# A change to a kernel

A Trainium2 kernel in raw Bass. Each change is traced through the code before it is run; then its result is given, and at the end why.

## The inputs

From the reference program:

~~~python
D_MODEL = 1024
BATCH = 1
SEQ = 512
DEPTH = 2
SWA_Q_HEADS = 8
SWA_KV_HEADS = 2
SWA_HEAD_DIM = 64
WINDOW = 128
ROT_DIM = SWA_HEAD_DIM // 4
ROPE_THETA = 500000.0
GDN_HEADS = 4
GDN_HEAD_DIM = 128
CONV_K = 4
GDN_CHUNK = 64
RET_HEADS = 4
RET_QK_DIM = 256
RET_V_DIM = 512
RET_CHUNK = 128
XPOS_THETA = 10000.0
N_GROUPS = 4
EXPERTS_PER_GROUP = 8
N_EXPERTS = N_GROUPS * EXPERTS_PER_GROUP
TOP_K = 2
D_EXPERT = 512
MOE_BLOCK = 128
EPS = 1e-6
SWA_Q_W = SWA_Q_HEADS * SWA_HEAD_DIM
SWA_KV_W = SWA_KV_HEADS * SWA_HEAD_DIM
GDN_W = GDN_HEADS * GDN_HEAD_DIM
EVEN_SPLITS = (SWA_Q_W, SWA_KV_W, SWA_KV_W, 3 * GDN_W, GDN_W, GDN_HEADS, GDN_HEADS)
EVEN_IN = SWA_Q_W + 2 * SWA_KV_W + 4 * GDN_W + 2 * GDN_HEADS
EVEN_MIX = SWA_Q_W + GDN_W
RET_QK_W = RET_HEADS * RET_QK_DIM
RET_V_W = RET_HEADS * RET_V_DIM
ODD_SPLITS = (RET_QK_W, RET_QK_W, RET_V_W, RET_V_W)
ODD_IN = 2 * RET_QK_W + 2 * RET_V_W
ODD_MIX = RET_V_W
kernel_name = 'hybrid_swa_gdn_retention_hmoe'
def setup_inputs(seed: int = 0) -> dict:
    key = jax.random.key(seed)
    ks = jax.random.split(key, 24)
    f32 = jnp.float32
    n_even = (DEPTH + 1) // 2
    n_odd = DEPTH // 2
    def normal(k, shape, scale):
        return jax.random.normal(k, shape, f32) * scale
    def gain(k, shape):
        return 1.0 + 0.02 * jax.random.normal(k, shape, f32)
    dt = jnp.exp(jax.random.uniform(ks[5], (n_even, GDN_HEADS), f32, np.log(1e-3), np.log(1e-1)))
    return {
        'x': normal(ks[0], (BATCH, SEQ, D_MODEL), 1.0),
        'ln_mix_even': gain(ks[1], (n_even, D_MODEL)),
        'w_in_even': normal(ks[2], (n_even, D_MODEL, EVEN_IN), D_MODEL ** -0.5),
        'conv_w_even': normal(ks[3], (n_even, CONV_K, 3 * GDN_W), CONV_K ** -0.5),
        'a_log_even': jnp.log(jax.random.uniform(ks[4], (n_even, GDN_HEADS), f32, 1.0, 16.0)),
        'dt_bias_even': dt + jnp.log(-jnp.expm1(-dt)),
        'q_gain_even': gain(ks[6], (n_even, SWA_HEAD_DIM)),
        'k_gain_even': gain(ks[7], (n_even, SWA_HEAD_DIM)),
        'sinks_even': normal(ks[8], (n_even, SWA_Q_HEADS), 1.0),
        'gdn_gain_even': gain(ks[9], (n_even, GDN_HEAD_DIM)),
        'w_out_even': normal(ks[10], (n_even, EVEN_MIX, D_MODEL), EVEN_MIX ** -0.5),
        'ln_mix_odd': gain(ks[11], (n_odd, D_MODEL)),
        'w_in_odd': normal(ks[12], (n_odd, D_MODEL, ODD_IN), D_MODEL ** -0.5),
        'w_out_odd': normal(ks[13], (n_odd, ODD_MIX, D_MODEL), ODD_MIX ** -0.5),
        'ln_ffn': gain(ks[14], (DEPTH, D_MODEL)),
        'w_router_group': normal(ks[15], (DEPTH, D_MODEL, N_GROUPS), D_MODEL ** -0.5),
        'b_router_group': normal(ks[16], (DEPTH, N_GROUPS), 0.01),
        'w_router_expert': normal(ks[17], (DEPTH, D_MODEL, N_EXPERTS), D_MODEL ** -0.5),
        'b_router_expert': normal(ks[18], (DEPTH, N_EXPERTS), 0.01),
        'w_gate': normal(ks[19], (DEPTH, N_EXPERTS, D_MODEL, D_EXPERT), D_MODEL ** -0.5),
        'w_up': normal(ks[20], (DEPTH, N_EXPERTS, D_MODEL, D_EXPERT), D_MODEL ** -0.5),
        'w_down': normal(ks[21], (DEPTH, N_EXPERTS, D_EXPERT, D_MODEL), D_EXPERT ** -0.5),
    }
def setup_inputs(seed=0):
    import zlib
    import numpy as np
    out = dict(_drawn_inputs(seed))
    spreads = {}
    factors = {'k_gain_even': 2.751}
    for name, (base, spread) in spreads.items():
        noise = np.random.default_rng([zlib.crc32(name.encode()), seed]).standard_normal(out[name].shape)
        drawn = base * np.exp(spread * noise) if base else spread * noise
        out[name] = jnp.asarray(drawn.astype(out[name].dtype))
    for name, factor in factors.items():
        out[name] = (out[name] * factor).astype(out[name].dtype)
    return out
~~~

## The kernel

This version passes the check below. Parts that the changes do not touch are left out, as marked.

~~~python
from contextlib import ExitStack
import numpy as np
import concourse.bass as bass
from concourse import mybir
F32 = mybir.dt.float32
F32R = mybir.dt.float32r
I32 = mybir.dt.int32
ALU = mybir.AluOpType
ACT = mybir.ActivationFunctionType
AX = mybir.AxisListType.X
P = 128
D = 1024
SEQ = 512
NT = SEQ // P
KT = D // P
EPS = 1e-6
BIG = 1e30
RING = 6
SLOT = 4096
AH, AKV, ADH = 8, 2, 64
AQK = AH + AKV
GH, GD, CONV, CH = 4, 128, 4, 128
LEVELS = 7
HB = CH // 2
RH, RQ, RV = 4, 256, 512
NG, EPG, NE, DE = 4, 8, 32, 512
# ... lines 27 to 47 left out
    half = ADH // 8
# ... lines 49 to 64 left out
def columns(tables):
    at, n = {}, 0
    for name, a in tables.items():
        at[name] = (n, n + a.shape[1])
        n += a.shape[1]
    return at, n
def program(nc, x, ln_mix_even, w_in_even, conv_w_even, a_log_even, dt_bias_even, q_gain_even, k_gain_even,
            sinks_even, gdn_gain_even, w_out_even, ln_mix_odd, w_in_odd, w_out_odd, ln_ffn,
            w_router_group, b_router_group, w_router_expert, b_router_expert, w_gate, w_up, w_down,
            const_even, const_odd, out, upto=4):
# ... lines 75 to 81 stand in the diff
            return ctx.enter_context(nc.sbuf_tensor(name, shape, dt))
        def sem(name):
            return ctx.enter_context(nc.semaphore(name))
        def sb_twin(name, shape):
            at = -(-nc.sbuf_base // 32) * 32
            t = sb(name, shape)
            return t, nc.alloc_sbuf_tensor_at(name + "_r", shape, F32R, offset=at)
        ring, ring_r = sb_twin("ring", [P, RING, SLOT])
        X = sb("X", [P, NT, D])
# ... lines 91 to 97 stand in the diff
        WR = sb("WR", [P, KT, NR])
        br = sb("br", [P, NR])
        gcol = sb("gcol", [P, 2, KT])
# ... lines 101 to 104 left out
        PB = [ctx.enter_context(nc.psum_tensor(f"bank{i}", [P, 512], F32)) for i in range(8)]
# ... lines 106 to 108 left out
        ident, ones = const("ident"), const("ones")
        HTU = ring_r[:, 1, :].rearrange("p (k n) -> p k n", k=KT)
        HTU0 = ring_r[:, 4, :].rearrange("p (k n) -> p k n", k=KT)
        WU0 = ring_r[:, 5, :]
        WU = [ring_r[:, 5, :], ring_r[:, 0, :]]
# ... lines 114 to 126 left out
        def slot_of(c):
            return ring[:, c % RING, :]
# ... lines 129 to 134 left out
        c_q = len(chunks)
# ... lines 136 to 148 left out
        c_moe = [len(chunks)]
# ... lines 150 to 160 left out
        odd_order = [("qk", 0)]
        for h in range(RH):
            odd_order += [("v", h), ("z", h)] + ([("qk", h + 1)] if h < RH - 1 else []) + [("out", h)]
        odd_at = {}
        RAW = RING // 2
# ... lines 166 to 170 left out
        c_moe.append(len(chunks))
        for i in range(NE // 2):
            chunks += [[None]] * 6
# ... lines 174 to 181 stand in the diff
        ss_done, rstd_done, xn_done, tr_done, tr_out_a, tr_out_d = (sem(s) for s in (
            "ss_done", "rstd_done", "xn_done", "tr_done", "tr_out_a", "tr_out_d"))
        act_step, dve_step, pool_step = sem("act_step"), sem("dve_step"), sem("pool_step")
        S = {}
        def sg(name):
            if name not in S:
                S[name] = sem(name)
            return S[name]
        class Steps:
            def __init__(self, eng, s):
                self.eng, self.sem, self.n = eng, s, 0
            def __call__(self, ins):
                ins.then_inc(self.sem, 1)
                self.n += 1
            def wait(self):
                self.eng.wait_ge(self.sem, self.n)
            def then(self, ins):
                self(ins)
                self.wait()
# ... lines 201 to 210 stand in the diff
            for t in range(NT):
                square_act(act, ph, t)
# ... lines 213 to 226 stand in the diff
                    pool.wait_ge(*(moe_wait(0, "routed", 1) if ph == 2 else (xn_done, NT * (ph // 2 + 1))))
# ... lines 228 to 266 stand in the diff
        qk_gain, sink_b, alog_b, dtb_b, gdn_gain = prm[:, 0:640], prm[:, 640:648], prm[:, 648:652], prm[:, 652:656], prm[:, 656:784]
        smalls = s_(400)
# ... lines 269 to 287 left out
        G_STAGES = dict(g_by_dve=("g_pre", "g_one", "g_gates", "g_left"), g_by_act=("g_exp", "g_ln"))
        def g_stage(name):
# ... lines 290 to 296 stand in the diff
            return c_q, WUQ, slice((i - 2) * SLOT // 4, (i - 1) * SLOT // 4)
        def split_kvq_act(act, i):
# ... lines 299 to 309 stand in the diff
            if n >= 4 * GH:
                return
            h, i = n // 4, n % 4
            c = gdn_at[h]
            act.wait_ge(w_landed[c % RING], landed(c))
# ... lines 315 to 318 left out
            act.copy(gdn_part(WU0, n), gdn_part(slot_of(c), n)).then_inc(sg("e_upper"), 1)
        def split_gdn_pool(pool, n):
            c = gdn_at[n // 4]
            pool.wait_ge(sg("e_upper"), E_GDN + n + 1)
            pool.tensor_tensor(gdn_part(ring_r[:, c % RING, :], n), gdn_part(slot_of(c), n), gdn_part(WU0, n).bitcast(F32), ALU.subtract).then_inc(sg("e_lower"), 1)
        def oute_part(i):
            return c_oute + i // 4, slice(i % 4 * SLOT // 4, (i % 4 + 1) * SLOT // 4)
        def split_oute_act(act, i):
            c, a = oute_part(i)
            act.wait_ge(sg("d_z"), GH)
            act.wait_ge(w_landed[c % RING], landed(c))
            act.copy(ring_r[:, 4 + i // 4, a], slot_of(c)[:, a]).then_inc(sg("e_upper"), 1)
# ... lines 331 to 347 stand in the diff
            pe.wait_ge(sg("a_proj_out"), 8)
            for n in range(5):
# ... lines 350 to 352 left out
            for t in range(NT):
# ... lines 354 to 358 left out
                pe.transpose(PB[6][:, t * P:(t + 1) * P], QKv[:, t, 512:640], ident).then_inc(sg("a_qt"), 1)
# ... lines 360 to 395 left out
        def attn_act(act, step):
# ... lines 397 to 425 left out
            for t in range(NT):
# ... lines 427 to 433 left out
                for hp in range(4):
                    act.wait_ge(sg("a_pt"), 4 * t + hp + 1)
                    o = PT[:, 2 * hp:2 * hp + 2, w]
                    act.copy(o, PB[4 + hp % 2][:, :].rearrange("p (h n) -> p h n", h=2)[:, :, w]).then_inc(sg("a_pt_out"), 1)
# ... lines 438 to 441 left out
        def attn_pool(pool, step):
            pool.wait_ge(sg("a_sums"), 1)
            step.then(pool.tensor_scalar(a_rs, a_ss, 1.0 / ADH, EPS, ALU.mult, ALU.add))
# ... lines 445 to 450 stand in the diff
            step.then(dve.tensor_tensor(gv(g_raw), A1[:, :, 768:772], bh(dtb_b), ALU.add))
            step.then(dve.tensor_scalar(g_val, g_raw, -1.0, None, ALU.mult))
# ... lines 453 to 455 left out
            dve.tensor_scalar(g_e, g_e, 1.0, None, ALU.add).then_inc(sg("g_by_dve"), 1)
# ... lines 457 to 467 left out
            dve.tensor_reduce(a_ss.rearrange("p (t h) -> p t h", t=NT), sq_tmp.rearrange("p t (h d) -> p t h d", d=ADH), AX, ALU.add).then_inc(sg("a_sums"), 1)
# ... lines 469 to 498 left out
            for t in range(NT):
# ... lines 500 to 518 left out
                dve.tensor_tensor(XN[:, t, 0:512].rearrange("p (h d) -> p h d", h=AH), PB[6][:, :].rearrange("p (h d) -> p h d", h=AH),
                                  a_rec[:, :, None].to_broadcast([P, AH, ADH]), ALU.mult).then_inc(sg("a_y"), 1)
# ... lines 521 to 527 left out
        def g_left_bank(eng, n):
            eng.wait_ge(*((sg("d_zs"), n // 4 + 1) if n % 4 == 3 else (sg("d_x"), 3 * (n // 4) + n % 4 + 1)))
        def gproj_pe(pe, n):
            if n >= 4 * GH:
# ... lines 532 to 538 stand in the diff
                mm = split_mm(pe, g_bank(n)[:, :], [a[:, k, :] for a in w], (HTU0[:, k, :], HT_r[:, k, :]), k == 0, k == KT - 1)
            mm.then_inc(sg("d_z" if s == 3 else "d_proj"), 1)
        def gproj_act(act, n):
# ... lines 542 to 544 left out
            if s < 3:
# ... lines 546 to 550 left out
                act.copy(xc[:, s, 3:515], g_bank(n)[:, :]).then_inc(sg("d_x"), 1)
# ... lines 552 to 607 left out
        def sq(bank, r, t, n=0):
            return bank[r, (n * NT + t) * HB:(n * NT + t + 1) * HB]
        def gdn_pe(pe):
# ... lines 611 to 639 left out
            def kk(h):
# ... lines 641 to 734 left out
        def gdn_act(act, step):
# ... lines 736 to 749 left out
            def scaled(h):
# ... lines 751 to 754 left out
                for t in range(NT):
# ... lines 756 to 760 left out
                    last = act.activation(H.vb[:, t, :], vT[:, t * P:(t + 1) * P], ACT.Copy, scale=vb_scale[:, b])
# ... lines 762 to 783 left out
            def out_squares(h):
                H = heads[h]
                act.wait_ge(sg("d_o_out"), nth(h, NT - 1, NT))
                for t in range(NT):
                    last = act.activation(H.e_dec[:, t, :], H.og[:, t, :], ACT.Square, accum_out=H.o_ss[:, t:t + 1])
# ... lines 789 to 838 left out
        def gdn_dve(dve, step):
# ... lines 840 to 864 left out
                dve.tensor_tensor(ring_r[:, c % RING, a], slot_of(c)[:, a], ring_r[:, 4 + i // 4, a].bitcast(F32), ALU.subtract).then_inc(sg("e_lower"), 1)
# ... lines 866 to 871 left out
            def products(h):
# ... lines 873 to 875 left out
                def within(b):
                    kk = (H.A, H.B)[b][:, :].rearrange("p (t s n) -> p t s n", t=2, s=2)
                    for r in HALVES:
                        step(dve.tensor_tensor(H.Ec[r, 2 * b:2 * b + 2, :], kk[r, :, 1, r], H.e_dec[r, 2 * b:2 * b + 2, r], ALU.mult))
                def across(b):
                    kk = (H.A, H.B)[b][:, :].rearrange("p (t s n) -> p t s n", t=2, s=2)
# ... lines 882 to 987 left out
        def oute_pe(pe):
            pe.wait_ge(sg("d_y"), GH)
# ... lines 990 to 996 left out
            for n in range(8):
# ... lines 998 to 1001 left out
                router_pe(pe, 0, n)
                for g in range(2):
# ... lines 1004 to 1010 stand in the diff
            router_pe(pe, 0, 8)
        def oute_act(act):
            for n in range(8):
                t, g = n // 2, n % 2
                act.wait_ge(sg("m_tr"), n + 1)
                act.copy(YTU[:, 4 * g:4 * g + 4, t * P:(t + 1) * P], PB[n % 4][:, :].rearrange("p (k q) -> p k q", k=4)).then_inc(sg("m_tr_a"), 1)
        def oute_dve(dve):
            for n in range(8):
                t, g = n // 2, n % 2
                at = (slice(None), slice(4 * g, 4 * g + 4), slice(t * P, (t + 1) * P))
                dve.wait_ge(sg("m_tr_a"), n + 1)
                dve.tensor_tensor(YTL[at], PB[n % 4][:, :].rearrange("p (k q) -> p k q", k=4), YTU[at].bitcast(F32), ALU.subtract).then_inc(sg("m_tr_d"), 1)
            router_gain(dve, 0)
            for n in range(8):
# ... lines 1025 to 1027 left out
                dve.tensor_tensor(xs, xs, PB[4 + n % 2][:, :], ALU.add).then_inc(resid, 1)
# ... lines 1029 to 1031 left out
        PAIRS = NE // 2
# ... lines 1033 to 1069 left out
        def moe_wait(l, name, value):
            if by := route_of(name):
                return sg(by), l * len(ROUTE[by]) + ROUTE[by].index(name) + value
            return moe_sem(l, name), value + l * PER_LAYER.get(name, 0)
# ... lines 1074 to 1152 left out
            dve.tensor_tensor(WR[:, :, :], WR[:, :, :], gcol[:, l, :, None].to_broadcast([P, KT, NR]), ALU.mult).then_inc(moe_sem(l, "gain"), 1)
# ... lines 1154 to 1185 left out
        def route_dve(dve, l, step):
# ... lines 1187 to 1213 left out
            dve.tensor_tensor(MM, M1, M2, ALU.add).then_inc(ms("masks"), 1)
# ... lines 1215 to 1219 left out
        def gates_dve(dve, l, step):
            ms = lambda n: moe_sem(l, n)
            mw = lambda n, v: moe_wait(l, n, v)
# ... lines 1223 to 1230 left out
            step(dve.tensor_tensor(GG, M1, M2, ALU.add))
            step.then(dve.tensor_reduce(cnt_f, PB[5][:, NT * NE:(NT + 1) * NE], AX, ALU.max))
# ... lines 1233 to 1238 stand in the diff
        def one(e):
            return slice(e, e + 1) if isinstance(e, int) else bass.ds(e, 1)
# ... lines 1241 to 1277 left out
        def comb_mm(pe, bank, m, b):
            t, half = m // 2, m % 2
            for i, part in enumerate((YU, YL)):
                mm = pe.matmul(bank[:, :], OT[b][:, t * P:(t + 1) * P], part[:, half * 512:(half + 1) * 512], start=(i == 0), stop=(i == 1))
            return mm
        def y_upper(act, half):
            return act.copy(YU[:, half * 512:(half + 1) * 512], BY[half][:, :])
        def y_lower(dve, half):
            o = (slice(None), slice(half * 512, (half + 1) * 512))
            return dve.tensor_tensor(YL[o], BY[half][:, :], YU[o].bitcast(F32), ALU.subtract)
        def hidden_mul(dve, b):
# ... lines 1289 to 1295 stand in the diff
        def w_two(l, q, k):
            return [slot_of(c_moe[l] + q + u).rearrange("p (k n) -> p k n", k=k) for u in range(2)]
        def pairs_loop(eng, pair):
# ... lines 1299 to 1305 left out
        def is_at(i, n):
            return isinstance(i, int) and i == n
        def experts_pe(pe, l):
            ms = lambda n: moe_sem(l, n)
            mw = lambda n, v: moe_wait(l, n, v)
            last = PAIRS - 1
# ... lines 1312 to 1316 left out
            def up(i):
                for u in range(2):
                    pe.wait_ge(*w_need(l, 2 + u, i))
                hidden_mm(pe, BU, range(2), w_two(l, 2, KT)).then_inc(ms("up"), 1)
# ... lines 1321 to 1333 left out
            def combine(i, b, ms_):
                for m in ms_:
# ... lines 1336 to 1344 stand in the diff
                    if is_at(i, 0):
                        pe.wait_ge(*mw("xn_lower", NT))
                if not is_at(i, 0):
# ... lines 1348 to 1425 left out
        def experts_act(act, l, step):
            ms = lambda n: moe_sem(l, n)
            mw = lambda n, v: moe_wait(l, n, v)
            last = PAIRS - 1
            def x_gathered(i, half):
                act.wait_ge(*mw("gat", 2 * i + half + 1))
                act.copy(XG[:, half * 512:(half + 1) * 512], BX[half][:, :]).then_inc(ms("xg"), 1)
            def slot_gates(i, b):
                act.wait_ge(*mw("ot", i + 1))
                if not (is_at(i, 0) or is_at(i, 1)):
                    act.wait_ge(*mw("comb", 8 * i - 8))
# ... lines 1437 to 1442 stand in the diff
                    y_upper(act, half).then_inc(ms("y_upper"), 1)
            def pair(i, b):
                more = not is_at(i, last)
# ... lines 1446 to 1450 left out
                act.copy(HHT, BH[:, :]).then_inc(ms("ht_out"), 1)
# ... lines 1452 to 1476 left out
        def experts_dve(dve, l, step):
            ms = lambda n: moe_sem(l, n)
            mw = lambda n, v: moe_wait(l, n, v)
            last = PAIRS - 1
            pair_slots = const("slot")[:, None, None, :].to_broadcast([P, NT, 2, SLOTS])
            by_pair = lambda a: a.rearrange("p t (u s) -> p t u s", u=2)
            def of_pair(a, i):
                cols = a[:, :, slice(2 * i, 2 * i + 2) if isinstance(i, int) else bass.ds(2 * i, 2)]
# ... lines 1485 to 1492 left out
            def hidden(i, b):
                dve.wait_ge(*mw("sil", i + 1))
                dve.wait_ge(*mw("gs_out", i + 1))
                dve.wait_ge(*mw("up", i + 1))
# ... lines 1497 to 1509 stand in the diff
                        add(i, m)
            def pair(i, b):
                more = not is_at(i, last)
# ... lines 1513 to 1539 left out
            with dve.If(n_most < SLOTS + 1):
                for m in range(8):
                    add(last, m)
# ... lines 1543 to 1550 stand in the diff
                dve.wait_ge(*mw("added", 8 * PAIRS))
                with dve.Fori(1, SEQ // SLOTS) as b:
                    dve.tensor_scalar(POSM, POSM, -float(SLOTS), None, ALU.add).then_inc(ms("v_pos"), 1)
                    dve.wait_ge(ms("v_pos"), b)
                    alone(dve)
                    with dve.Fori(0, PAIRS) as i:
# ... lines 1557 to 1571 left out
                        for m in range(8):
                            ins = dve.tensor_tensor(x_part(m), x_part(m), PB[m][:, :], ALU.add)
                        ins.then_inc(over_done(l, "v_added"), 1)
# ... lines 1575 to 1585 stand in the diff
                c = c_moe[l] + q
                sp.wait_ge(*(released[c - RING] if is_at(i, 0) else freed(l, q, i)))
                src = mats[q // 2].rearrange("e (p k) n -> p e (k n)", p=P)[:, one(2 * i + q % 2), :]
                sp.dma_start(slot_of(c), src.rearrange("p e n -> p (e n)"), max_dma_last_dim=4096).then_inc(w_landed[c % RING], 16)
# ... lines 1590 to 1594 left out
        def overflow_sp(sp, l):
            ms = lambda n: moe_sem(l, n)
            mw = lambda n, v: moe_wait(l, n, v)
            sp.wait_ge(*mw("routed", 1))
            n_most = sp.value_load(cnt[0:1, 0:1], min_val=0, max_val=SEQ)
            with sp.If(n_most > SLOTS):
                sp.wait_ge(*mw("y", NE))
                with sp.Fori(1, SEQ // SLOTS) as b:
                    with sp.Fori(0, PAIRS) as i:
                        n = (b - 1) * PAIRS + i
                        for q, name in enumerate(("v_g0", "v_g1", "v_u0", "v_u1", "v_y0", "v_y1")):
                            src = (w_gate[l], w_up[l], w_down[l])[q // 2].rearrange("e (p k) n -> p e (k n)", p=P)[:, bass.ds(2 * i + q % 2, 1), :]
                            sp.dma_start(w_over(l), src.rearrange("p e n -> p (e n)"), max_dma_last_dim=4096).then_inc(ms("v_w"), 16)
                            sp.wait_ge(*over_wait(l, name, n))
# ... lines 1609 to 1623 left out
        VO = XN[:, 0:2, :].rearrange("p a (b n) -> p (a b) n", b=2)
        ZS = XN[:, 2:4, :].rearrange("p a (b n) -> p (a b) n", b=2)
# ... lines 1626 to 1647 stand in the diff
        left = [(sg(a), b) for a, b in left]
        def ret_qk_pe(pe, h):
            j, c, w = odd_chunk("qk", h)
            w = [a.rearrange("p (k s n) -> p k s n", k=KT, s=2) for a in w]
            for s in range(2):
                for par in range(2):
                    if h:
                        pe.wait_ge(sg("r_o_out"), NT * (h - 1) + 2 * s + par + 1)
# ... lines 1656 to 1661 stand in the diff
            ret_qk_pe(pe, 0)
            for h in range(RH):
                j, c, w = odd_chunk("v", h)
                w = [a.rearrange("p (k n) -> p k n", k=KT) for a in w]
                for t in range(NT):
# ... lines 1667 to 1670 left out
                    for k in range(KT):
                        if t == 0:
                            pe.wait_ge(sg("r_lower"), 4 * j + k // 2 + 1)
# ... lines 1674 to 1747 left out
        def ret_act(act, step):
            act.wait_ge(odd_in, 16)
            at = lambda name, h: odd_at[name, h][0]
# ... lines 1751 to 1756 left out
            for h in range(RH):
                split_act(act, at("z", h))
                for t in range(NT):
                    act.wait_ge(sg("r_v"), NT * h + t + 1)
                    act.copy(VO[:, t, :], PB[4 + t % 2][:, :]).then_inc(sg("r_v_out"), 1)
                z_out(h, 0)
                split_act(act, at("qk", h + 1) if h < RH - 1 else at("out", h))
                for t in range(NT):
                    act.wait_ge(sg("r_o"), NT * h + t + 1)
                    step.then(act.activation(OY[:, t, :], PB[t][:, :], ACT.Square, accum_out=r_ss[:, t:t + 1]))
                    act.copy(OY[:, t, :], PB[t][:, :]).then_inc(sg("r_o_out"), 1)
# ... lines 1768 to 1775 left out
                if h < RH - 1:
                    split_act(act, at("v", h + 1))
# ... lines 1778 to 1791 stand in the diff
            def rotate(h, which):
                for s, R in which:
# ... lines 1794 to 1801 left out
                    dve.tensor_tensor(R[:, 1, :], rtmp[2], rtmp[3], ALU.add).then_inc(sg("r_rot"), 1)
                    step.wait()
                    dve.wait_ge(sg("r_rot"), 2 * h + s + 1)
            def yt_lower(h, t):
                dve.wait_ge(sg("r_yt"), NT * h + t + 1)
                dve.tensor_tensor(YTl[:, t], PB[6 + t % 2][:, :].rearrange("p (j q) -> p j q", j=4), YTr[:, t].bitcast(F32), ALU.subtract).then_inc(sg("r_ytl"), 1)
# ... lines 1808 to 1853 left out
        stored = sem("stored")
        R_END = (0, R_EVEN, R_MOE0, R_ODD, R_MOE1)[upto]
        block = ctx.enter_context(nc.Block())
# ... lines 1857 to 1865 stand in the diff
                    sp.wait_ge(sg("d_qd"), GH)
                elif c == gdn_at[1]:
                    sp.wait_ge(sg("a_proj"), 8)
                elif c >= RING:
                    sp.wait_ge(*released[c - RING])
                for dst, src in chunks[c]:
                    sp.dma_start(dst(slot_of(c)), src).then_inc(w_landed[c % RING], 16)
# ... lines 1873 to 1883 stand in the diff
                overflow_sp(sp, 1)
            for t in range(NT):
                sp.wait_ge(resid, R_END - NT + t + 1 if upto == 4 else R_END)
                sp.dma_start(out[0].rearrange("(t p) d -> p t d", p=P)[:, t, :], X[:, t, :]).then_inc(stored, 16)
            sp.wait_ge(stored, 16 * NT)
        @block.gpsimd
# ... lines 1890 to 1899 stand in the diff
                             (alog_b, a_log_even[0:1, :].to_broadcast([P, GH])),
                             (dtb_b, dt_bias_even[0:1, :].to_broadcast([P, GH])),
                             (gdn_gain, gdn_gain_even[0:1, :].to_broadcast([P, GD]))):
                pool.dma_start(dst, src).then_inc(params_in, 16)
            pool.dma_start(cwr[0:48, :], conv_w_even[0].rearrange("i (c n) -> (i c) n", n=P)).then_inc(params_in, 16)
            if upto > 1:
                route_pool(pool, 0)
            if upto > 1:
                pool.dma_start(gcol[:, :, :], ln_ffn.rearrange("l (p k) -> p l k", p=P)).then_inc(gcol_in, 16)
# ... lines 1909 to 1911 left out
            for n in range(4, 4 * GH):
                split_gdn_pool(pool, n)
# ... lines 1914 to 1929 stand in the diff
        @block.scalar
# ... lines 1931 to 1937 stand in the diff
            gdn_act(act, step)
            oute_act(act)
            for l in range(2):
                if upto > 2 * l + 1:
                    router_act(act, l)
# ... lines 1943 to 1959 stand in the diff
            for l in range(2):
                if upto > 2 * l + 1:
# ... lines 1962 to 1968 stand in the diff
            norm_pe(pe, 0)
            attn_pe(pe)
# ... lines 1971 to 1998 left out
~~~

## The check

Each version is built for the chip and then run in the instruction-level simulator with its race detector on. The run must end, and the outputs must be finite and agree with the reference within bounds. A version can fail by a data race, a semaphore race, a deadlock, NaN or inf, wrong values, a read of memory that it has not written, or a refusal by the build. The simulator fills memory that was never written with NaN and refuses most reads of bytes that still belong to an earlier tile.

## Change 1, to the kernel above

~~~diff
--- before.py
+++ after.py
@@ -75,7 +75,7 @@
     tab_even, tab_odd = constants()
     ce, n_even = columns(tab_even)
     co, n_odd = columns(tab_odd)
-    gains = {0: ln_mix_even[0:1, :], 2: ln_mix_odd[0:1, :]}
+    gains = (ln_mix_even, ln_mix_odd)
     ctx = ExitStack()
     with ctx:
         def sb(name, shape, dt=F32):
@@ -91,7 +91,7 @@
         XN, XN_r = sb_twin("XN", [P, NT, D])
         HT, HT_r = sb_twin("HT", [P, KT, SEQ])
         CE = sb("CE", [P, n_even])
-        gainB = sb("gainB", [P, D])
+        gmix = sb("gmix", [P, 2, KT])
         sumsq = sb("sumsq", [P, NT])
         rstd = sb("rstd", [P, NT])
         mhalf = sb("mhalf", [P, 64])
@@ -174,8 +174,8 @@
         def landed(c):
             return 16 * sum(len(chunks[d]) for d in range(c % RING, c + 1, RING))
         w_landed = [sem(f"w_landed{s}") for s in range(RING)]
-        x_in, consts_in, params_in, odd_in, gain_in, router_in, gcol_in = (sem(s) for s in (
-            "x_in", "consts_in", "params_in", "odd_in", "gain_in", "router_in", "gcol_in"))
+        ident_in, consts_in, params_in, odd_in, gain_in, router_in, gcol_in = (sem(s) for s in (
+            "ident_in", "consts_in", "params_in", "odd_in", "gain_in", "router_in", "gcol_in"))
         mhalf_set = sem("mhalf_set")
         turns = sem("turns")
         resid = sem("resid")
@@ -201,10 +201,11 @@
         def alone(eng):
             eng.sem_inc(turns, 1)
         R_EVEN, R_MOE0, R_ODD, R_MOE1 = 8, 12, 12 + 32, 12 + 32 + 4
-        TR_OUT = (0, 8, 12, 20, 24)
+        TR_OUT = (0, 16, 20, 36, 40)
+        NORM_BANKS = {0: ((0, 1, 2, 3), (0, 1, 2, 3)), 2: ((6, 7, 0, 1), (2, 3, 4, 5))}
         def x_wait(eng, ph, t):
             if ph == 0:
-                eng.wait_ge(x_in if t < 2 else sg("x_in_late"), 16)
+                eng.wait_ge(sg(f"x_in{t}"), 16)
             else:
                 eng.wait_ge(resid, [0, 2 * (t + 1), R_EVEN + t + 1, R_ODD - 8 + 2 * (t + 1)][ph])
         def norm_act(act, ph):
@@ -213,14 +214,19 @@
         def square_act(act, ph, t):
             x_wait(act, ph, t)
             act.activation(XN[:, t, :], X[:, t, :], ACT.Square, accum_out=sumsq[:, t:t + 1]).then_inc(ss_done, 1)
-        def norm_act_out(act, ph, after=lambda n: None):
-            if ph:
-                act.wait_ge(*moe_wait(0, "y", NE))
-            for n in range(8):
-                t, kk = n // 2, n % 2
-                act.wait_ge(tr_done, 8 * ph + n + 1)
-                act.copy((HTU if ph else HTU0)[:, 4 * kk:4 * kk + 4, t * P:(t + 1) * P], PB[n % 4][:, :].rearrange("p (k q) -> p k q", k=4)).then_inc(tr_out_a, 1)
-                after(n)
+        def norm_at(ph, q, k):
+            cols = (slice(None), k, slice(2 * q * P, 2 * (q + 1) * P))
+            bank = PB[NORM_BANKS[ph][q][k // 2]][:, (k % 2) * 2 * P:(k % 2 + 1) * 2 * P]
+            return cols, bank, gmix[:, ph // 2, k:k + 1]
+        def norm_act_out(act, ph, q):
+            if q == 0:
+                act.wait_ge(gain_in, 32)
+                if ph:
+                    act.wait_ge(*moe_wait(0, "y", NE))
+            for k in range(KT):
+                at, bank, gain = norm_at(ph, q, k)
+                act.wait_ge(tr_done, 8 * ph + 4 * q + k // 2 + 1)
+                act.activation((HTU if ph else HTU0)[at], bank, ACT.Copy, scale=gain).then_inc(tr_out_a, 1)
         def norm_pool(pool, ph, step, tiles=range(NT)):
             for t in tiles:
                 if ph and t == 0:
@@ -228,39 +234,32 @@
                 pool.wait_ge(ss_done, NT * ph + t + 1)
                 step.then(pool.tensor_scalar(rstd[:, t:t + 1], sumsq[:, t:t + 1], 1.0 / D, EPS, ALU.mult, ALU.add))
                 pool.tensor_tensor(rstd[:, t:t + 1], rstd[:, t:t + 1], mhalf[:, 0:1], ALU.pow).then_inc(rstd_done, 1)
-        def gain_pool(pool, ph):
-            if ph:
-                pool.wait_ge(xn_done, NT)
-            pool.dma_start(gainB[:, :], gains[ph].to_broadcast([P, D])).then_inc(gain_in, 16)
+        def gain_pool(pool):
+            for i in range(2):
+                pool.dma_start(gmix[:, i, :], gains[i][0].rearrange("(p k) -> p k", p=P)).then_inc(gain_in, 16)
+        def rstd_diag(t):
+            return XN[:, t, 0:P]
         def norm_dve(dve, ph, t):
-            if t < 0 or ph >= upto:
-                return
+            if ph == 0 and t == 0:
+                dve.wait_ge(ident_in, 16)
+                dve.wait_ge(gain_in, 32)
             dve.wait_ge(rstd_done, NT * ph + t + 1)
-            dve.wait_ge(gain_in, 16 * (ph // 2 + 1))
-            x_wait(dve, ph, t)
-            dve.scalar_tensor_tensor(XN[:, t, :].rearrange("p (a c) -> p c a", a=2), X[:, t, :].rearrange("p (c a) -> p c a", a=2),
-                                     rstd[:, t:t + 1], gainB[:, :].rearrange("p (c a) -> p c a", a=2),
-                                     ALU.mult, ALU.mult).then_inc(xn_done, 1)
-        def norm_dve_out(dve, ph):
-            for n in range(8):
-                t, kk = n // 2, n % 2
-                dve.wait_ge(tr_out_a, TR_OUT[ph] + n + 1)
-                at = (slice(None), slice(4 * kk, 4 * kk + 4), slice(t * P, (t + 1) * P))
-                dve.tensor_tensor(HT_r[at], PB[n % 4][:, :].rearrange("p (k q) -> p k q", k=4), (HTU if ph else HTU0)[at].bitcast(F32), ALU.subtract).then_inc(tr_out_d, 1)
+            dve.tensor_scalar(rstd_diag(t), ident, rstd[:, t:t + 1], None, ALU.mult).then_inc(xn_done, 1)
+        def norm_dve_out(dve, ph, q, ks):
+            for k in ks:
+                at, bank, gain = norm_at(ph, q, k)
+                dve.wait_ge(tr_out_a, TR_OUT[ph] + KT * q + k + 1)
+                dve.scalar_tensor_tensor(HT_r[at], bank, gain, (HTU if ph else HTU0)[at].bitcast(F32), ALU.mult, ALU.subtract).then_inc(tr_out_d, 1)
         def norm_pe(pe, ph):
-            if ph == 0:
-                pe.wait_ge(consts_in, 16)
-            for n in range(8):
-                t, kk = n // 2, n % 2
+            for t in range(NT):
+                q, half = t // 2, t % 2
                 pe.wait_ge(xn_done, NT * (ph // 2) + t + 1)
-                if n >= 4:
-                    pe.wait_ge(tr_out_d, TR_OUT[ph] + n - 3)
-                for j in range(4):
-                    k = 4 * kk + j
-                    mm = pe.transpose(PB[n % 4][:, j * P:(j + 1) * P], XN[:, t, (k % 2) * 512 + k // 2:(k % 2 + 1) * 512:4], ident)
-                mm.then_inc(tr_done, 1)
-            pe.wait_ge(tr_out_a, TR_OUT[ph + 1])
-            pe.wait_ge(tr_out_d, TR_OUT[ph + 1])
+                for k in range(KT):
+                    if ph == 0 and t == 2 and k % 2 == 0:
+                        pe.wait_ge(tr_out_d, k + 2)
+                    mm = pe.matmul(norm_at(ph, q, k)[1][:, half * P:(half + 1) * P], X[:, t, k:D:KT], rstd_diag(t), start=True, stop=True)
+                    if half and k % 2:
+                        mm.then_inc(tr_done, 1)
         s_ = Carve(SCR, SCR_N)
         prm = s_(640 + 8 + 4 + 4 + 128)
         cwr, cw = s_(128), s_(48)
@@ -290,7 +289,7 @@
             by = next(k for k, v in G_STAGES.items() if name in v)
             return sg(by), G_STAGES[by].index(name) + 1
         WUQ = ring_r[:, 3, :]
-        E_GDN, E_OUT = 6, 6 + 4 * GH
+        E_GDN, E_OUT, E_KVQ = 6, 6 + 4 * GH, 6
         def kvq_part(i):
             if i < 2:
                 return c_kv, WU0, slice(i * KT * 132, (i + 1) * KT * 132)
@@ -299,11 +298,10 @@
             c, up, a = kvq_part(i)
             act.wait_ge(w_landed[c], landed(c))
             act.copy(up[:, a], slot_of(c)[:, a]).then_inc(sg("e_upper"), 1)
-        def split_kvq_pool(pool):
-            for i in range(6):
-                c, up, a = kvq_part(i)
-                pool.wait_ge(sg("e_upper"), i + 1)
-                pool.tensor_tensor(ring_r[:, c, a], slot_of(c)[:, a], up[:, a].bitcast(F32), ALU.subtract).then_inc(sg("e_lower"), 1)
+        def split_kvq_dve(dve, i):
+            c, up, a = kvq_part(i)
+            dve.wait_ge(sg("e_upper"), i + 1)
+            dve.tensor_tensor(ring_r[:, c, a], slot_of(c)[:, a], up[:, a].bitcast(F32), ALU.subtract).then_inc(sg("kvq_lower"), 1)
         def gdn_part(a, n):
             return a.rearrange("p (k s n) -> p k s n", k=KT, s=4)[:, :, n % 4, :]
         def split_gdn_act(act, n):
@@ -331,17 +329,21 @@
         def attn_pe(pe):
             for n in range(8):
                 c, t = (c_kv, n) if n < 4 else (c_q, n - 4)
+                if n in (0, 2):
+                    pe.wait_ge(tr_out_d, KT * (n // 2 + 1))
                 if n >= 4:
                     pe.wait_ge(sg("a_proj_out"), n - 3)
                 width = 264 if n < 4 else 512
                 w = [a[:, 0:KT * width].rearrange("p (k n) -> p k n", k=KT) for a in (WU0 if n < 4 else WUQ, ring_r[:, c, :])]
                 for k in range(KT):
                     if n % 4 == 0 and k % 2 == 0:
-                        pe.wait_ge(sg("e_lower"), 1 + k // 4 if n == 0 else 3 + k // 2)
+                        pe.wait_ge(sg("kvq_lower"), 1 + k // 4 if n == 0 else 3 + k // 2)
                     mm = split_mm(pe, PB[4 + n % 4][:, 0:width], [a[:, k, t * P:(t + 1) * P] for a in (HTU0, HT_r)], [a[:, k, :] for a in w], k == 0, k == KT - 1)
                 mm.then_inc(sg("a_proj"), 1)
             pe.wait_ge(*g_stage("g_gates"))
             pe.wait_ge(params_in, PARAMS)
+            pe.wait_ge(consts_in, 16)
+            pe.wait_ge(ident_in, 16)
             pe.transpose(PB[2][:, 0:48], cwr[0:48, :], ident[0:48, 0:48]).then_inc(sg("d_cw"), 1)
             pe.matmul(PB[0][:, 0:16], const("cum"), g_val, start=True, stop=True)
             pe.matmul(PB[1][:, 0:16], const("chunk"), g_val, start=True, stop=True).then_inc(sg("g_cum"), 1)
@@ -445,6 +447,7 @@
             pool.tensor_tensor(a_rs, a_rs, mhalf[:, 0:40], ALU.pow).then_inc(sg("a_rstd"), 1)
         def attn_dve(dve, step):
             dve.wait_ge(params_in, PARAMS)
+            dve.wait_ge(consts_in, 16)
             dve.wait_ge(sg("a_proj_out"), 4)
             gv = lambda a: a.rearrange("p (t h) -> p t h", t=NT)
             bh = lambda a: a[:, None, :].to_broadcast([P, NT, 4])
@@ -532,7 +535,7 @@
                 return
             h, s = n // 4, n % 4
             w = [a.rearrange("p (k s n) -> p k s n", k=KT, s=4)[:, :, s, :] for a in (WU0, ring_r[:, gdn_at[h] % RING, :])]
-            pe.wait_ge(sg("e_lower"), E_GDN + n + 1)
+            pe.wait_ge(sg("e_lower"), E_GDN - E_KVQ + n + 1)
             if n >= 3:
                 g_left_bank(pe, max(m for m in range(n) if g_bank(m) is g_bank(n)))
             for k in range(KT):
@@ -1004,7 +1007,7 @@
                     w = [ring_r[:, i, :].rearrange("p (k n) -> p k n", k=4) for i in (4 + g, (c_oute + g) % RING)]
                     for j in range(4):
                         if n == 0:
-                            pe.wait_ge(sg("e_lower"), E_OUT + 4 * g + j + 1)
+                            pe.wait_ge(sg("e_lower"), E_OUT - E_KVQ + 4 * g + j + 1)
                         mm = split_mm(pe, PB[4 + n % 2][:, :], [a[:, 4 * g + j, t * P:(t + 1) * P] for a in (YTU, YTL)],
                                       [a[:, j, half * 512:(half + 1) * 512] for a in w], g + j == 0, g == 1 and j == 3)
                 mm.then_inc(sg("m_out"), 1)
@@ -1233,6 +1236,8 @@
             dve.tensor_copy(cnt[:, :], cnt_f).then_inc(ms("routed"), 1)
             dve.wait_ge(*mw("routed", 1))
         BX, BH, BOT, BY, BC = PB[0:2], PB[2], PB[3], PB[4:6], PB[6:8]
+        def comb_bank(i, m):
+            return PB[(6 + m) % 8] if is_at(i, PAIRS - 1) else BC[m % 2]
         BG, BU = BX
         def freed(l, q, n):
             return moe_wait(l, ("gate", "up", "y")[q // 2], n if q < 4 else 2 * n)
@@ -1289,7 +1294,7 @@
             return dve.scalar_tensor_tensor(SIL, SIL, GSL[:, b:b + 1], BU[:, :], ALU.mult, ALU.mult)
         def x_part(m):
             return X[:, m // 2, (m % 2) * 512:(m % 2) * 512 + 512]
-        w_over = lambda l: slot_of(c_moe[l])
+        w_over = lambda l: slot_of(c_moe[l] + 4)
         def w_need(l, q, i):
             c = c_moe[l] + q
             return w_landed[c % RING], landed(c) + 16 * i
@@ -1336,9 +1341,9 @@
                     if m == 0:
                         pe.wait_ge(*mw("y_lower", 2 * i + 2))
                         pe.wait_ge(*mw("ot_out", i + 1))
-                    if not (is_at(i, 0) and m < 2):
+                    if m < 2 if is_at(i, last) else not (is_at(i, 0) and m < 2):
                         pe.wait_ge(*mw("added", 8 * i + m - 1))
-                    comb_mm(pe, BC[m % 2], m, b).then_inc(ms("comb"), 1)
+                    comb_mm(pe, comb_bank(i, m), m, b).then_inc(ms("comb"), 1)
             def gather(i, half):
                 if half == 0:
                     pe.wait_ge(*mw("oh", i + 1))
@@ -1437,6 +1442,8 @@
                 ot_gates(act, b).then_inc(ms("gs_out"), 1)
             def y_out(i):
                 for half in range(2):
+                    if l == 0 and is_at(i, last) and upto > 2:
+                        split_act(act, 0, (2 * half, 2 * half + 1))
                     act.wait_ge(*mw("y", 2 * i + half + 1))
                     if not is_at(i, 0):
                         act.wait_ge(*mw("comb", 8 * i))
@@ -1497,13 +1504,15 @@
                 hidden_mul(dve, b).then_inc(ms("hh"), 1)
             def y_out(i):
                 for half in range(2):
+                    if l == 0 and is_at(i, last) and upto > 2:
+                        split_lower(dve, 0, (2 * half, 2 * half + 1))
                     dve.wait_ge(*mw("y_upper", 2 * i + half + 1))
                     y_lower(dve, half).then_inc(ms("y_lower"), 1)
             def add(i, m):
                 dve.wait_ge(*mw("comb", 8 * i + m + 1))
                 if not is_at(i, 0):
                     dve.wait_ge(*mw("added", 8 * i + m - 7))
-                dve.tensor_tensor(x_part(m), x_part(m), BC[m % 2][:, :], ALU.add).then_inc(ms("added"), 1)
+                dve.tensor_tensor(x_part(m), x_part(m), comb_bank(i, m)[:, :], ALU.add).then_inc(ms("added"), 1)
             def adds(i, ms_):
                 if not is_at(i, -1):
                     for m in ms_:
@@ -1543,8 +1552,8 @@
                     if m % 2:
                         dve.wait_ge(*mw("added", 8 * last + m + 1))
                         dve.sem_inc(resid, 1)
-                    if m % 2 and l == 0:
-                        norm_dve(dve, 2, m // 2 - 1)
+                    if m in (5, 7) and l == 0 and upto > 2:
+                        norm_dve(dve, 2, m // 2 - 2)
             with dve.If(n_most > SLOTS):
                 for m in range(8):
                     add(last, m)
@@ -1575,11 +1584,9 @@
                         dve.wait_ge(*over_wait(l, "v_added", n))
                         alone(dve)
                 dve.sem_inc(resid, NT)
-                if l == 0:
-                    for t in range(NT - 1):
+                if l == 0 and upto > 2:
+                    for t in range(2):
                         norm_dve(dve, 2, t)
-            if l == 0:
-                norm_dve(dve, 2, NT - 1)
         def experts_sp(sp, l):
             mats = (w_gate[l], w_up[l], w_down[l])
             def load(i, q):
@@ -1626,22 +1633,22 @@
         def odd_chunk(name, h):
             j, c = odd_at[name, h]
             return j, c, (WU[j % 2], ring_r[:, c % RING, :])
-        def split_act(act, j):
+        def split_act(act, j, qs=range(4)):
             c = odd_at[odd_order[j]][1]
             act.wait_ge(w_landed[c % RING], landed(c))
             if j < 2:
                 act.wait_ge(*moe_wait(0, ("up", "y")[j], (PAIRS, NE)[j]))
             else:
                 act.wait_ge(*left[j - 2])
-            for q in range(4):
+            for q in qs:
                 at = slice(q * SLOT // 4, (q + 1) * SLOT // 4)
                 act.copy(WU[j % 2][:, at], slot_of(c)[:, at]).then_inc(sg("r_upper"), 1)
-        def split_pool(pool, j):
+        def split_lower(eng, j, qs=range(4)):
             c = odd_at[odd_order[j]][1]
-            for q in range(4):
+            for q in qs:
                 at = slice(q * SLOT // 4, (q + 1) * SLOT // 4)
-                pool.wait_ge(sg("r_upper"), 4 * j + q + 1)
-                pool.tensor_tensor(ring_r[:, c % RING, at], slot_of(c)[:, at], WU[j % 2][:, at].bitcast(F32), ALU.subtract).then_inc(sg("r_lower"), 1)
+                eng.wait_ge(sg("r_upper"), 4 * j + q + 1)
+                eng.tensor_tensor(ring_r[:, c % RING, at], slot_of(c)[:, at], WU[j % 2][:, at].bitcast(F32), ALU.subtract).then_inc(sg("r_lower"), 1)
         left = []
         for name, h in odd_order:
             left.append({"qk": ("r_qk", 2 * h + 2), "v": ("r_v", NT * (h + 1)), "z": ("r_z", NT * (h + 1)), "out": ("r_out", 8 * (h + 1))}[name])
@@ -1656,6 +1663,8 @@
                     for k in range(KT):
                         if s + par == 0:
                             pe.wait_ge(sg("r_lower"), 4 * j + k // 2 + 1)
+                            if h == 0:
+                                pe.wait_ge(tr_out_d, TR_OUT[2] + KT + k + 1)
                         mm = split_mm(pe, PB[2 * s + par][:, :], [a[:, k, s, par:RQ:2] for a in w], (HTU[:, k, :], HT_r[:, k, :]), k == 0, k == KT - 1)
                 mm.then_inc(sg("r_qk"), 1)
         def ret_pe(pe):
@@ -1778,14 +1787,14 @@
         def ret_pool(pool, step):
             at = lambda name, h: odd_at[name, h][0]
             for h in range(RH):
-                split_pool(pool, at("z", h))
-                split_pool(pool, at("qk", h + 1) if h < RH - 1 else at("out", h))
+                split_lower(pool, at("z", h))
+                split_lower(pool, at("qk", h + 1) if h < RH - 1 else at("out", h))
                 pool.wait_ge(sg("r_o_out"), NT * (h + 1))
                 step.then(pool.tensor_scalar(r_rs, r_ss, 1.0 / RV, EPS, ALU.mult, ALU.add))
                 pool.tensor_tensor(r_rs, r_rs, mhalf[:, 0:NT], ALU.pow).then_inc(sg("r_rstd"), 1)
                 if h < RH - 1:
-                    split_pool(pool, at("out", h))
-                    split_pool(pool, at("v", h + 1))
+                    split_lower(pool, at("out", h))
+                    split_lower(pool, at("v", h + 1))
         def ret_dve(dve, step):
             dve.wait_ge(odd_in, 16)
             cs, sn = const_odd_("xcos"), const_odd_("xsin")
@@ -1857,9 +1866,10 @@
         @block.sync
         def _(sp):
             tokens = x[0].rearrange("(t p) d -> p t d", p=P)
-            sp.dma_start(X[:, 0:2, :], tokens[:, 0:2, :]).then_inc(x_in, 16)
-            sp.dma_start(X[:, 2:4, :], tokens[:, 2:4, :]).then_inc(sg("x_in_late"), 16)
-            sp.dma_start(CE[:, :], const_even).then_inc(consts_in, 16)
+            sp.dma_start(X[:, 0, :], tokens[:, 0, :]).then_inc(sg("x_in0"), 16)
+            sp.dma_start(ident, const_even[:, 0:P]).then_inc(ident_in, 16)
+            for t in range(1, NT):
+                sp.dma_start(X[:, t, :], tokens[:, t, :]).then_inc(sg(f"x_in{t}"), 16)
             def load(c):
                 if c in (c_oute, c_oute + 1):
                     sp.wait_ge(sg("d_kk"), GH)
@@ -1873,11 +1883,16 @@
             for c in range(c_moe[0]):
                 if chunks[c]:
                     load(c)
+                if c == c_q:
+                    sp.dma_start(CE[:, P:], const_even[:, P:]).then_inc(consts_in, 16)
+            odd_chunks = [odd_at[name][1] for name in odd_order]
             if upto > 1:
                 experts_sp(sp, 0)
+                for c in odd_chunks[0:RAW] if upto > 2 else ():
+                    load(c)
                 overflow_sp(sp, 0)
             if upto > 2:
-                for c in (odd_at[name][1] for name in odd_order):
+                for c in odd_chunks[RAW:]:
                     load(c)
             if upto > 3:
                 experts_sp(sp, 1)
@@ -1890,10 +1905,9 @@
         def _(pool):
             step = Steps(pool, pool_step)
             pool.memset(mhalf[:, :], -0.5).then_inc(mhalf_set, 1)
-            gain_pool(pool, 0)
+            gain_pool(pool)
             pool.wait_ge(mhalf_set, 1)
             norm_pool(pool, 0, step)
-            split_kvq_pool(pool)
             for dst, src in ((qk_gain[:, 0:512].rearrange("p (h d) -> p h d", h=AH), q_gain_even[0:1, None, :].to_broadcast([P, AH, ADH])),
                              (qk_gain[:, 512:640].rearrange("p (h d) -> p h d", h=AKV), k_gain_even[0:1, None, :].to_broadcast([P, AKV, ADH])),
                              (sink_b, sinks_even[0:1, :].to_broadcast([P, AH])),
@@ -1914,16 +1928,13 @@
             gdn_pool(pool, step)
             if upto > 1:
                 norm_pool(pool, 1, step)
-                if upto > 2:
-                    gain_pool(pool, 2)
                 pool.wait_ge(*moe_wait(0, "logits3", 1))
                 pool.dma_start(SCR[:, CO_AT:SCR_N], const_odd).then_inc(odd_in, 16)
             if upto > 2:
                 if upto > 3:
                     route_pool(pool, 1)
                 norm_pool(pool, 2, step)
-                split_pool(pool, 0)
-                split_pool(pool, 1)
+                split_lower(pool, 1)
                 ret_pool(pool, step)
             if upto > 3:
                 norm_pool(pool, 3, step)
@@ -1931,7 +1942,10 @@
         def _(act):
             step = Steps(act, act_step)
             norm_act(act, 0)
-            norm_act_out(act, 0, lambda n: split_kvq_act(act, (n - 3) // 2) if n in (3, 5) else None)
+            norm_act_out(act, 0, 0)
+            for i in range(2):
+                split_kvq_act(act, i)
+            norm_act_out(act, 0, 1)
             for i in range(2, 6):
                 split_kvq_act(act, i)
             attn_act(act, step)
@@ -1943,17 +1957,24 @@
                     route_act(act, l)
                     experts_act(act, l, step)
                 if l == 0 and upto > 2:
-                    split_act(act, 0)
                     norm_act(act, 2)
-                    norm_act_out(act, 2)
+                    for q in range(2):
+                        norm_act_out(act, 2, q)
                     split_act(act, 1)
                     ret_act(act, step)
         @block.vector
         def _(dve):
             step = Steps(dve, dve_step)
-            for t in range(NT):
+            for t in range(3):
                 norm_dve(dve, 0, t)
-            norm_dve_out(dve, 0)
+            norm_dve_out(dve, 0, 0, range(2))
+            norm_dve(dve, 0, 3)
+            norm_dve_out(dve, 0, 0, range(2, KT))
+            for i in range(2):
+                split_kvq_dve(dve, i)
+            norm_dve_out(dve, 0, 1, range(KT))
+            for i in range(2, 6):
+                split_kvq_dve(dve, i)
             attn_dve(dve, step)
             gdn_dve(dve, step)
             oute_dve(dve)
@@ -1962,7 +1983,11 @@
                     route_dve(dve, l, step)
                     experts_dve(dve, l, step)
                 if l == 0 and upto > 2:
-                    norm_dve_out(dve, 2)
+                    norm_dve(dve, 2, 2)
+                    norm_dve_out(dve, 2, 0, range(2))
+                    norm_dve(dve, 2, 3)
+                    norm_dve_out(dve, 2, 0, range(2, KT))
+                    norm_dve_out(dve, 2, 1, range(KT))
                     ret_dve(dve, step)
         @block.tensor
         def _(pe):
~~~

### Trace

1. The diff in order.
- Gains become `gmix` [P,2,KT]; `gainB` is gone.
- `x_in` becomes `ident_in` plus `x_in0..3`; `CE` loads in two parts.
- `TR_OUT` is now (0,16,20,36,40), with a new `NORM_BANKS`.
- The norm becomes a matmul of `X` by `rstd_diag` in `XN[:, t, 0:P]`. Gain is applied while leaving PSUM.
- The kv/q lower split moves from gpsimd to vector, on `kvq_lower`; `e_lower` waits drop by 6.
- `attn_pe` gains `tr_out_d`, `consts_in` and `ident_in` waits; `attn_dve` gains `consts_in`.
- `comb_bank` spreads the last pair over eight banks; `w_over` moves to `c_moe[l] + 4`.
- Odd chunk 0 is split inside the last `y_out`. Three odd loads go before `overflow_sp`.
- `norm_dve` and `norm_dve_out` are interleaved at both norms.

2. Is the new product the same mathematics? The matmul is `lhsT.T @ rhs`, with lhsT = `X[:, t, k:D:KT]` (128 tokens by 128 features) and rhs = diag(rstd). The output is [feature 8m+k, token], scaled by rstd. The old columns `(k%2)*512 + k//2` step 4, after the even/odd split, also name X column 8m+k. The gain view `"(p k) -> p k"` puts gain[8p+k] at `gmix[p, k]`. The values agree. Off-diagonal zeros multiply finite X.

3. Are the operands legal? `scalar_tensor_tensor` has one PSUM tensor, a [P,1] scalar and one SBUF tensor, all [P,256] and starting at partition 0. It computes bank*gain - upper. `ACT.Copy` with an AP scale already occurs in `scaled`. Both writes go to SBUF. The matmul's operands are both fp32, each output 128 columns inside one bank. Every `start=True` matmul is a complete group, so clearing the bank's bits loses nothing.

4. Counts in norm 0. `tr_done` increments for odd t and odd k: 4 per q, 8 per phase, matching `8*ph + 4*q + k//2 + 1`. With q=1, k=7 the wait is 8. `tr_out_a` and `tr_out_d` each reach 16, equal to `TR_OUT[1]`. Phase 2 runs from 20 to 36. The router's four remain in 16..20. Hidden uses of `TR_OUT` cannot be read here.

5. Reuse of banks 0..3 in norm 0. At t=2, k=0 TensorE waits `tr_out_d` 2, so both halves of bank 0 have been read; k=6 waits 8. DVE reads follow the scalar reads through `tr_out_a`. t=3 writes banks already reclaimed. Evacuation of q=1 starts only after its `tr_done`.

6. Can the norm 0 order lock? Vector: diag 0,1,2; out k=0,1; diag 3; out k=2..7; kvq 0,1; q=1; kvq 2..5. Scalar: squares; q=0; splits 0,1; q=1; splits. TensorE's t=2 needs `xn_done` 3 and `tr_out_d` 2, both earlier on vector. kvq 0 needs `e_upper` 1, which scalar produces without needing q=1. No cycle.

7. Is anything read before it lands? `norm_dve` at t=0 waits `ident_in` 16 and `gain_in` 32, the full total of two DMAs. X reaches TensorE through `x_in{t}`, `ss_done`, `rstd_done`, `xn_done`. The `ident` load takes `const_even[:, 0:P]`, which needs ident first in the table; that line is left out. The remaining constants are awaited by `attn_dve` and by `attn_pe` before `const("cum")`.

8. Projection: n=0,1 use tokens 0..255 after `tr_out_d` 8; n=2 waits 16. `kvq_lower` 1..2 serve kv and 3..6 serve q. `e_lower` then starts at 0: gdn waits n+1, and output weights wait 16+1 onward. The old total 6+16 less 6 agrees.

9. A pairing to question: scalar reads bank 0 columns 256:512 for k=1 while vector, released by `tr_out_a` 1, reads columns 0:256. The Trainium skill's PSUM page counts two engines reading one bank and quadrant together as a collision on hardware. Formerly one copy emptied the whole bank before vector began. Both accesses here are reads, so no bytes depend on their order and no memory race of values exists; whether the detector counts read against read is not shown by any printed line. This remains the open risk, present for each even k.

10. Last pair's combine: m=0..7 use banks 6,7,0,1,2,3,4,5. m=0 waits `added` 119, the add of pair 14's m=6; m=1 waits 120. Bank 0/1 readers finish before hh, bank 2 before `ht_out`, bank 3 before `ot_out`, banks 4/5 before `y_lower` 32. The m==0 waits and TensorE's own order close those. Vector adds use the same `comb_bank`.

11. Norm 2 banks: q=0 uses 6,7,0,1. Diag 0 is issued after m=5, whose completion was awaited, so banks 6,7,0,1,2,3 are free. q=1 needs diag 2, after all adds, so 2..5 are free. In the overflow branch, diags 0,1 come after everything; both branches give two `xn_done`, and diags 2,3 follow outside.

12. Ring slots: `WU[0]` is slot 5 (awaits up), `WU[1]` slot 0 (awaits y), `HTU` slot 1 (awaits y). That fits MoE q0..q5 in slots 2,3,4,5,0,1, though the chunk arithmetic is left out. The early odd loads then take 2,3,4. `w_over` q=4 is slot 0, free after `y` NE, and `WU[1]` is written only after `resid` reports the overflow finished. The old slot 2 would have clashed; the new one does not.

13. Early split: scalar waits `up` 16, necessarily met before y of the last pair, and SP's load needs only released gate/up slots. Vector waits `r_upper` 1,2, then 3,4 after the first `y_lower`; scalar issues 3,4 after its first `y_upper`. No cycle. Does `r_lower` mix incrementers? Gpsimd's j=1 needs `r_upper` 5, issued after `resid`, after vector's four. Ordered.

14. `ret_qk_pe` waits `tr_out_d` 28+k+1, ending at 36. Bank 0 was emptied with q=0 (28); banks 1..3 are written after the k=7 wait. `VO` in `XN` is written after `r_v`, behind the diag reads on TensorE.

15. Weighing: counts, banks, slots and cross-engine order close. The riskiest new access is TensorE's rewrite of banks 0..3 at t=2, closed by `pe.wait_ge(tr_out_d, k + 2)`. The remaining doubt is step 9, the simultaneous reads of one bank, with the unseen table order behind it. A pass is forecast.

Verdict before the run: it passes the check (chance of passing: 75 in 100).

### Result

The version failed with a data race.

~~~text
PsumBankConflict: PSUM bank conflict (core 0): DVE READ(bank0) and the earlier Activation READ(bank0) both use PSUM bank 0, partitions 0-31, and nothing orders them: the earlier instruction is Activation instruction #6 and engine DVE is only synchronized with Activation instructions through #5.
Prior Instruction I-684 : ACT Activation wait:S[tr_done]>=1 out=[dt.float32r@ring_r_49_set+16896:[[24576, 128], [1, 256]]] in=[dt.float32@bank0_set+256:[[512, 128], [1, 256]], 0, dt.float32@gmix_set+1:[[16, 128], [1, 1]], 0] func=ActivationFunctionType.Copy  update:S[tr_out_a]++1
Current Instruction I-2012 : DVE TensorScalarPtr wait:S[tr_out_a]>=1 out=[dt.float32r@HT_r_51_set:[[4096, 128], [1, 256]]] in=[dt.float32@bank0_set:[[512, 128], [1, 256]], dt.float32@gmix_set:[[16, 128], [1, 1]], dt.float32@ring_r_49_set+16384:[[24576, 128], [1, 256]]] op0=AluOpType.mult reverse0=False op1=AluOpType.subtract reverse1=False apply_transpose=False is_tensor_scalar_addr=False is_scalar_tensor_tensor=True is_tensor_tensor_scan=False negate_second_output=False  update:S[tr_out_d]++1
~~~

## Trying a fix

Step 9 found it. Scalar instruction #6, `k` 1 from offset 256 of `bank0`, waits `tr_done` 1; the vector read of `k` 0 waits `tr_out_a` 1, only #5. The even-`k` vector wait must cover both scalar reads of its bank, in every phase and `q`.

~~~diff
--- before.py
+++ after.py
@@ -249,5 +249,5 @@
             for k in ks:
                 at, bank, gain = norm_at(ph, q, k)
-                dve.wait_ge(tr_out_a, TR_OUT[ph] + KT * q + k + 1)
+                dve.wait_ge(tr_out_a, TR_OUT[ph] + KT * q + k // 2 * 2 + 2)
                 dve.scalar_tensor_tensor(HT_r[at], bank, gain, (HTU if ph else HTU0)[at].bitcast(F32), ALU.mult, ALU.subtract).then_inc(tr_out_d, 1)
         def norm_pe(pe, ph):
~~~

For `k` 0 and 1 the vector engine now waits for 2 evacuations, up to 8 per `q`, so both scalar reads of a bank precede both vector reads. Scalar's rewrite-side read at `q` 1 already follows `tr_out_d` through TensorE. The final counts stay 16 and 36, and scalar's second copy of a bank waits for the same `tr_done` count as its first, so no cycle appears. The risk left is another fault hidden behind this first stop, in the last combine, the second norm or left-out lines. Chance of passing: 77 in 100.

The patched version passed the check.

The run confirms that the longer wait removes the reported conflict and that no further fault stops this check; the patched version was not run on a chip. The patch cures the fault. It gives up only VectorE's read of an even k beside ScalarE's read of the odd k in the same bank, which was the fault itself. VectorE may still read one bank while ScalarE reads the next. The printed lines show no other place to mend.

## Why change 1 failed

The rule is in the message and in the Trainium skill's PSUM page: two engines on one bank and quadrant collide, reads against reads and disjoint columns included. Before the change, one `act.copy` emptied a whole bank and gave one increment. The page measures status 1004 and wrong data for overlapping readers, so on a chip the values read could be wrong whenever the two reads overlap.

The trace in hindsight. Step 9 cited the rule and then set it aside: "Both accesses here are reads, so no bytes depend on their order". The skill's PSUM page says colliding readers mostly get wrong data, so the values do depend on keeping the two reads apart. Whether the checker counts reads was treated as unknown, though that page counts reads against reads as a collision.

Step 5 is also incomplete: "DVE reads follow the scalar reads through `tr_out_a`" is true only of the scalar reads up to the same k, which for an even k are not all those of the same bank. Step 15 says that "banks" and "cross-engine order close", which is false for the two reads of step 9, and forecast a pass over a conflict that the printed waits left unordered.

To carry over. When an evacuation is cut from one instruction per PSUM bank to several, check that every access of the other engine to the same bank and quadrant is ordered, one way or the other, against each of these pieces, not just the matching one; reads against reads count. Here the other engine's wait was made to cover the last scalar read of the bank.
